# A change to a kernel

A Trainium2 kernel in raw Bass. Each change is traced through the code before it is run; then its result is given, and at the end why.

## The inputs

From the reference program:

~~~python
D_MODEL = 1024
BATCH = 1
SEQ = 512
DEPTH = 1
DEC_BATCH = 8
DEC_SEQ = 4
PAST_LEN = 2048
PAGE_SIZE = 128
POOL_WINDOWS = (2, 4, 8, 16)
N_POOL_GROUPS = len(POOL_WINDOWS)
POOL_GROUP = D_MODEL // 8
POOL_WIDTH = N_POOL_GROUPS * POOL_GROUP
POOL_BUF = max(POOL_WINDOWS) - 1
N_HEADS = 8
N_KV_HEADS = 2
HEAD_DIM = 64
GROUP = N_HEADS // N_KV_HEADS
Q_WIDTH = N_HEADS * HEAD_DIM
KV_WIDTH = N_KV_HEADS * HEAD_DIM
WINDOW = 128
ROPE_THETA = 10000.0
N_BRANCH = 2
IN_WIDTH = POOL_WIDTH + Q_WIDTH + 2 * KV_WIDTH + N_BRANCH * D_MODEL
D_FF = ((8 * D_MODEL // 3 + 127) // 128) * 128
ALPHA = (2.0 * DEPTH) ** 0.25
BETA = (8.0 * DEPTH) ** -0.25
LN_EPS = 1e-5
NEG_INF = -1e30
kernel_name = "hybrid_pool_swa_macaron_deepnorm_step"
_drawn_inputs = setup_inputs
def setup_inputs(seed: int = 0) -> dict:
    key = jax.random.key(seed)
    ks = jax.random.split(key, 32)
    f32 = jnp.float32
    wb = min(WINDOW, PAST_LEN)
    def nrm(k, shape, scale):
        return jax.random.normal(k, shape, f32) * scale
    L = DEPTH
    return {
        "x_prompt": nrm(ks[0], (BATCH, SEQ, D_MODEL), 1.0),
        "x_sample": nrm(ks[1], (DEC_BATCH, DEC_SEQ, D_MODEL), 1.0),
        "cache_pool_u": nrm(ks[2], (L, DEC_BATCH, POOL_BUF, POOL_WIDTH), 1.0),
        "cache_k_win": nrm(ks[3], (L, DEC_BATCH, wb, N_KV_HEADS, HEAD_DIM), 1.0),
        "cache_v_win": nrm(ks[4], (L, DEC_BATCH, wb, N_KV_HEADS, HEAD_DIM), 1.0),
        "w_in": nrm(ks[5], (L, D_MODEL, IN_WIDTH), D_MODEL ** -0.5),
        "pool_w_grp": nrm(ks[6], (L, N_POOL_GROUPS, POOL_GROUP, POOL_GROUP), POOL_GROUP ** -0.5),
        "pool_scale": 1.0 + nrm(ks[7], (L, POOL_WIDTH), 0.1),
        "attn_sinks": nrm(ks[8], (L, N_HEADS), 0.5),
        "w_pool_out": nrm(ks[9], (L, POOL_WIDTH, D_MODEL), POOL_WIDTH ** -0.5),
        "w_attn_out": nrm(ks[10], (L, Q_WIDTH, D_MODEL), Q_WIDTH ** -0.5),
        "w_out": nrm(ks[11], (L, D_MODEL, D_MODEL), BETA * D_MODEL ** -0.5),
        "ffn1_w1": nrm(ks[12], (L, D_MODEL, D_FF), D_MODEL ** -0.5),
        "ffn1_w3": nrm(ks[13], (L, D_MODEL, D_FF), D_MODEL ** -0.5),
        "ffn1_w2": nrm(ks[14], (L, D_FF, D_MODEL), BETA * D_FF ** -0.5),
        "ffn2_w1": nrm(ks[15], (L, D_MODEL, D_FF), D_MODEL ** -0.5),
        "ffn2_w3": nrm(ks[16], (L, D_MODEL, D_FF), D_MODEL ** -0.5),
        "ffn2_w2": nrm(ks[17], (L, D_FF, D_MODEL), BETA * D_FF ** -0.5),
        "ln1_g": 1.0 + nrm(ks[18], (L, D_MODEL), 0.02),
        "ln1_b": nrm(ks[19], (L, D_MODEL), 0.02),
        "ln2_g": 1.0 + nrm(ks[20], (L, D_MODEL), 0.02),
        "ln2_b": nrm(ks[21], (L, D_MODEL), 0.02),
        "ln3_g": 1.0 + nrm(ks[22], (L, D_MODEL), 0.02),
        "ln3_b": nrm(ks[23], (L, D_MODEL), 0.02),
    }
def setup_inputs(seed=0):
    import zlib
    import numpy as np
    out = dict(_drawn_inputs(seed))
    spreads = {}
    factors = {'attn_sinks': 48.981,
     'ln1_g': 2.865,
     'ln1_b': 2.783,
     'ln2_g': 7.78,
     'ln2_b': 16.409,
     'ln3_g': 22.589,
     'ln3_b': 23.235}
    for name, (base, spread) in spreads.items():
        noise = np.random.default_rng([zlib.crc32(name.encode()), seed]).standard_normal(out[name].shape)
        drawn = base * np.exp(spread * noise) if base else spread * noise
        out[name] = __import__('jax').numpy.asarray(drawn.astype(out[name].dtype))
    for name, factor in factors.items():
        out[name] = (out[name] * factor).astype(out[name].dtype)
    return out
~~~

## The kernel

This version passes the check below. Parts that the changes do not touch are left out, as marked.

~~~python
from contextlib import ExitStack
import numpy as np
import concourse.bass as bass
from concourse import mybir
P = 128
D = 1024
KD = D // P
SEQ = 512
DB, DS = 8, 4
NS = DB * DS
T = SEQ + NS
C = T // 2
PAST = 2048
FF = 2816
KF = FF // P // 2
POOLW = 512
WINDOWS = (2, 4, 8, 16)
NG = len(WINDOWS)
BUF = 15
SEG = BUF + DS
LINE = BUF + SEQ + DB * SEG
H, KV, HD = 8, 2, 64
GQ = H // KV
WIN = 128
NBLK = SEQ // WIN
CTXK = DB * WIN
SKEYS = CTXK + NS
QOFF, KOFF = POOLW, POOLW + H * HD
VOFF, GOFF = KOFF + KV * HD, KOFF + 2 * KV * HD
ALPHA = 2.0 ** 0.25
EPS = 1e-5
THETA = 10000.0
NEG = -1e30
SLOTS = 4
RAWS = 4
LAG = 2
UP, DOWN = 2 * KF, KD
MIX1 = 42
FFN_UNITS = 2 * (UP + DOWN)
MIX_BASE = FFN_UNITS
WO_BASE = MIX_BASE + MIX1
FFN2_BASE = WO_BASE + KD
UNITS = FFN2_BASE + FFN_UNITS
F32 = mybir.dt.float32
F32R = mybir.dt.float32r
ALU = mybir.AluOpType
ACT = mybir.ActivationFunctionType
AX = mybir.AxisListType
U_V, U_K, U_Q, U_GA, U_PA, U_GB = 4, 5, 6, 10, 18, 26
TOK_TILES = [(0, 128, 0), (128, 128, 0), (256, 16, 0), (272, 128, 1), (400, 112, 1), (512, 32, 1)]
STAGES = {1: ["poolctx"], 1.5: ["kctx"], 6: ["uout"], 8: ["vkout"], 9: ["grp0"], 10: ["S0"], 10.5: ["grp1"],
          11.5: ["S1"], 12.5: ["T0"], 13.5: ["PV0"], 14: ["S2"], 15: ["T1"], 16: ["PV1"], 16.5: ["S3"], 17: ["T2"],
          18: ["PV2"], 19: ["Sa"], 20: ["Sb"], 21: ["T3"], 22.5: ["PV3"], 24: ["Ta"], 25: ["Tb"], 27: ["PVs"]}
POOLED_AT = {7: (3, 2), 8: (1, 0)}
EXP_AT = [10.5, 12, 14.5, 17, 21]
DIVIDE_AT = [11.5, 13, 15, 18, 23]
GROUPS = {"grp0": (0, 1), "grp1": (2, 3)}
ROUNDS = [name for step in sorted(STAGES) for name in STAGES[step]]
READS = {"poolctx": NG, "kctx": 2, "uout": 2, "grp0": 4, "grp1": 4, "vkout": 4, "Sa": 3, "Sb": 3, "Ta": 3, "Tb": 3,
         "T0": 2, "PVs": 1}
READS |= {f"S{n}": 4 for n in range(NBLK)} | {f"T{n}": 4 for n in range(1, NBLK)} | {f"PV{n}": 1 for n in range(NBLK)}
def freed(name):
    return sum(READS[r] for r in ROUNDS[:ROUNDS.index(name) + 1])
def freed_before(name):
    return freed(name) - READS[name]
def written(name):
    return ROUNDS.index(name) + 1
def is_proj(m):
    return U_PA <= m < U_GB or m >= U_GB and (m - U_GB) % 2 == 1
def program(nc, a, out):
    ctx = ExitStack()
    with ctx:
        def sb(name, shape, dt=F32, where=None):
            return (where or ctx).enter_context(nc.sbuf_tensor(name, shape, dt))
        def sem(name):
            return ctx.enter_context(nc.semaphore(name))
        act_hi = sb("act_hi", [P, KD, T], F32R)
        act_lo = sb("act_lo", [P, KD, T], F32R)
        y = sb("y", [P, KD, T])
        ring_hi = sb("ring_hi", [P, SLOTS, KD, P], F32R)
        ring_lo = sb("ring_lo", [P, SLOTS, KD, P], F32R)
        raw = sb("raw", [P, RAWS, KD, P])
        band = sb("band", [P, 2 * WIN])
        smask = sb("smask", [P, SKEYS])
        ident = sb("ident", [P, P])
        mean_w = sb("mean_w", [P, P + 1])
        inv_cnt = sb("inv_cnt", [P, NG, max(WINDOWS)])
        vecs = sb("vecs", [P, VEC_ROWS])
        ln_gb = vecs[:, 0:6 * KD].rearrange("p (i k) -> p i k", i=6)
# ... lines 90 to 102 left out
        MAX, NEG_MAX, SINK, SUM, DEN, REC = range(6)
# ... lines 104 to 111 left out
        with ExitStack() as mix_mem:
            m1 = sb("m1", [P, KD, T], F32, mix_mem)
            with ExitStack() as early_mem:
                cos_sin = sb("cos_sin", [P, 2, T], F32, early_mem)
                vT = sb("vT", [P, T], F32, early_mem)
                grp_w = sb("grp_w", [P, NG, P], F32, early_mem)
            att_lo = sb("att_lo", [P, GQ, T], F32R, mix_mem)
            with ExitStack() as q_mem:
                qT = sb("qT", [P, GQ, T], F32, q_mem)
            att_hi = sb("att_hi", [P, GQ, T], F32R, mix_mem)
            with ExitStack() as win_mem:
                wins = sb("wins", [P, NG + 2, LINE], F32, win_mem)
            with ExitStack() as branch_mem:
                pz_hi = sb("pz_hi", [P, NG, T], F32R, branch_mem)
                pz_lo = sb("pz_lo", [P, NG, T], F32R, branch_mem)
                p1 = sb("p1", [P, H * 2 * WIN], F32, branch_mem)
                with ExitStack() as line_mem:
                    line = sb("line", [P, NG, LINE], F32, line_mem)
                pT = sb("pT", [P, 4 * LINE], F32, branch_mem)
                kT = sb("kT", [P, T], F32, branch_mem)
                vN = sb("vN", [P, NBLK + 1, P], F32, branch_mem)
                kctxT = sb("kctxT", [P, CTXK], F32, branch_mem)
                vctx = sb("vctx", [P, DB, P], F32, branch_mem)
                u_new = sb("u_new", [P, NG, NS], F32, branch_mem)
                q_new = sb("q_new", [P, GQ * NS], F32, branch_mem)
            m_hi = sb("m_hi", [P, KD, T], F32R, mix_mem)
            m_lo = sb("m_lo", [P, KD, T], F32R, mix_mem)
        kctx = [m1[:, i, 0:4 * WIN].rearrange("p (b n) -> p b n", n=P) for i in range(2)]
        rows_k = p0[:, 2 * POOLW:2 * POOLW + 2 * P].rearrange("p (a n) -> p a n", a=2)
        scaled = p1[:, 0:3 * T].rearrange("p (g t) -> p g t", g=3)
        uctx = p1[:, 0:POOLW]
        rows_u = p0[:, 0:2 * POOLW].rearrange("p (a n) -> p a n", a=2)
        psum = ctx.enter_context(nc.psum_tensor("psum", [P, 8, 512], F32))
# ... lines 145 to 180 left out
        z_done = sem("z_done")
        poolz_done = sem("poolz_done")
        m_done = [sem(f"m_done{c}") for c in range(2)]
        att_mm = sem("att_mm")
        att_free = sem("att_free")
# ... lines 186 to 193 left out
        def tok(c):
            return slice(c * C, c * C + C)
        def unit_kind(u):
            for base in (0, FFN2_BASE):
                if base <= u < base + FFN_UNITS:
                    return KD if (u - base) % (UP + DOWN) < UP else KF
            m = u - MIX_BASE
            return NG if m < MIX1 and is_proj(m) else KD
        def bank_of(u, c):
            if MIX_BASE <= u < FFN2_BASE:
                return 2 * c + u % 2
            return 4 * c + u % ring_of(u)
        def ring_of(u):
            return 2 if MIX_BASE - DOWN <= u < FFN2_BASE or u >= UNITS - DOWN else 4
        def stat_bank(l, c):
            return 7 if c else (2, 4, 2)[l]
        def sq_slot(c, o):
            return 4 * c + (o if o < 4 else 1 + (o - 4) % 3)
        def splits(b, s, upto=DOWN + LAG - 2):
            if b + DOWN not in (MIX_BASE, FFN2_BASE, UNITS):
                return [b + s + 2]
            if b + DOWN == UNITS:
                return [b + s + 2] if s + 2 < DOWN else []
            if s < DOWN:
                return [b + s + 2]
            return [] if s == DOWN else [b + DOWN + 2, b + DOWN + 3][:upto - DOWN - LAG + 3]
        SQ_OPS = KD - 2
        def sq_op(l, o):
            return SQ_OPS * l + max(o - 1, 1)
        def y_before(l):
            return (DOWN, 2 * DOWN, 4 * DOWN)[l]
        @block.sync
        def _(sp):
            def w_tiles(w, k0, kn):
                return w[0, k0 * P:(k0 + kn) * P, :].rearrange("(k p) n -> p k n", p=P)
            def load(slot, src, kn, cols):
                first = kn // 2 if kn <= KD else KD
                sp.dma_start(raw[:, slot, 0:first, :], src[:, 0:first, cols]).then_inc(raw_in[slot], 16)
                dst = raw[:, slot, first:kn, :] if kn <= KD else ext_raw[:, slot, :, :]
                sp.dma_start(dst, src[:, first:kn, cols]).then_inc(raw_in[slot], 16)
            def raw_free(u):
                if not isinstance(u, int) or u >= RAWS:
                    sp.wait_ge(lo_done, u - (RAWS - 1))
            def ffn_loads(base, w1, w3, w2):
                w1k, w3k = w_tiles(w1, 0, KD), w_tiles(w3, 0, KD)
                for half in range(2):
# ... lines 240 to 251 left out
                    with sp.Fori(0, DOWN // 4) as o:
                        for n in range(4):
                            raw_free(o * 4 + (b + UP + n))
                            load((b + UP + n) % RAWS, w2k, KF, bass.ds(o * (4 * P) + n * P, P))
            for i, (t0, n, _) in enumerate(TOK_TILES):
                src = a["x_prompt"][0, t0:t0 + n, :] if t0 < SEQ else a["x_sample"].rearrange("b t d -> (b t) d")
                sp.dma_start(xin[0:n, i, :], src).then_inc(x_in[i], 16)
# ... lines 259 to 263 left out
            win_k = w_tiles(a["w_in"], 0, KD)
            wpo_k = w_tiles(a["w_pool_out"], 0, NG)
            wo_k = w_tiles(a["w_out"], 0, KD)
            first_cols = [g * P for g in reversed(range(NG))] + [VOFF, KOFF]
            for m in range(MIX1):
                u = MIX_BASE + m
                slot = u % RAWS
                raw_free(u)
                o = (m - U_GB) // 2 if m >= U_GB else m - (U_PA if m >= U_PA else U_GA)
                if m < U_Q:
                    load(slot, win_k, KD, slice(first_cols[m], first_cols[m] + P))
                elif m < U_GA:
                    for kv in range(KV):
                        c0 = QOFF + kv * GQ * HD + (m - U_Q) * HD
                        sp.dma_start(raw[:, slot, :, kv * HD:(kv + 1) * HD],
                                     win_k[:, :, c0:c0 + HD]).then_inc(raw_in[slot], 16)
                elif not is_proj(m):
                    c0 = GOFF + (m >= U_GB) * D + o * P
                    load(slot, win_k, KD, slice(c0, c0 + P))
                elif m < U_GB:
                    load(slot, wpo_k, NG, slice(o * P, o * P + P))
                else:
                    for kv in range(KV):
                        src = a["w_attn_out"][0, kv * GQ * HD:(kv + 1) * GQ * HD, o * P:o * P + P]
                        sp.dma_start(raw[kv * HD:(kv + 1) * HD, slot, 0:GQ, :],
                                     src.rearrange("(j d) n -> d j n", d=HD)).then_inc(raw_in[slot], 16)
            for o in range(KD):
                raw_free(WO_BASE + o)
                load((WO_BASE + o) % RAWS, wo_k, KD, slice(o * P, o * P + P))
            ffn_loads(FFN2_BASE, a["ffn2_w1"], a["ffn2_w3"], a["ffn2_w2"])
            for i, (t0, n, _) in enumerate(TOK_TILES):
                sp.wait_ge(yout_done, 2 * min(i + 1, 3) + max(i - 2, 0))
                if i >= 3:
                    sp.wait_ge(yout_v_done, i - 2)
                dst = out["y_prompt"][0, t0:t0 + n, :] if t0 < SEQ else out["y_sample"].rearrange("b t d -> (b t) d")
                sp.dma_start(dst, xin[0:n, i, :]).then_inc(stored, 16)
            sp.wait_ge(stored, 16 * len(TOK_TILES))
            sp.wait_ge(side_stored, 16 * SIDE_STORES)
        @block.gpsimd
        def _(pool):
            pool.wait_ge(x_in[-1], 16)
            for i, name in enumerate(("ln1_g", "ln1_b", "ln2_g", "ln2_b", "ln3_g", "ln3_b")):
                pool.dma_start(p0[i * KD:(i + 1) * KD, 0:P], a[name][0].rearrange("(k p) -> k p", p=P)) \
                    .then_inc(vec_in, 16)
# ... lines 308 to 314 left out
            assert len(loads) == CONST_DMAS
            for dst, src in loads:
                pool.dma_start(dst, src, allow_slow_non_contiguous=True).then_inc(consts_in, 16)
            def norm_sums(l, c, o):
                if 1 <= o < KD - 1:
# ... lines 320 to 328 left out
                for k in range(1 if o == 3 else o, o + 1) if 3 <= o < KD - 1 else ():
                    pool.wait_ge(sq_done[c], sq_op(l, k))
                    if k > 1:
                        pool.wait_ge(sqsum_done[c], (KD - 2) * l + k - 1)
                    total = sq[:, 4 * c, :]
                    pool.tensor_tensor(total, total, sq[:, sq_slot(c, k), :], ALU.add).then_inc(sqsum_done[c], 1)
            def all_norm_sums(l):
                for s in range(DOWN + LAG):
                    norm_sums(l, 0, s)
                    norm_sums(l, 1, s - LAG)
# ... lines 339 to 342 left out
            all_norm_sums(0)
            pool.wait_ge(mm_done[0], FFN_UNITS)
            pool.wait_ge(mm_done[1], FFN_UNITS)
            pool.memset(line[:, :, 0:BUF], 0.0).then_inc(win_step, 1)
            pool.dma_start(uctx[0:DB * BUF, :], a["cache_pool_u"][0].rearrange("b t w -> (b t) w")) \
                .then_inc(mixer_in, 16)
            for i in range(2):
                pool.dma_start(kctx[i], a["cache_k_win"][0, 4 * i:4 * i + 4].rearrange("b t h d -> t b (h d)")) \
                    .then_inc(mixer_in, 16)
            pool.dma_start(vctx[:, :, :], a["cache_v_win"][0].rearrange("b t h d -> t b (h d)")).then_inc(mixer_in, 16)
            pool.dma_start(inv_cnt[:, :, :], a["c_inv_cnt"]).then_inc(mixer_in, 16)
            pool.dma_start(cos_sin[:, :, :], a["c_cos_sin"]).then_inc(mixer_in, 16)
            pool.dma_start(grp_w[:, :, :], a["pool_w_grp"][0].rearrange("g c d -> c g d")).then_inc(mixer_in, 16)
            pool.wait_ge(att_free, freed("poolctx"))
            steps = 1
            for n, g in enumerate(reversed(range(NG))):
                for c in range(2):
                    pool.wait_ge(evac[c], MIX_BASE + n + 1)
                pool.wait_ge(win_step, steps)
                if n:
                    pool.wait_ge(win_done, n)
                src = line[:, g, :]
                for i in range(g + 1):
                    sh = 1 << i
                    lo = 2 * sh - 1
                    if i:
                        pool.wait_ge(win_step, steps)
                    dst = wins[:, g if i == g else NG + i % 2, :]
                    ins = pool.tensor_tensor(dst[:, lo:LINE], src[:, lo:LINE], src[:, lo - sh:LINE - sh], ALU.add)
                    ins.then_inc(win_done if i == g else win_step, 1)
                    steps += i < g
                    src = dst
            pool.wait_ge(att_free, freed("uout"))
            pool.dma_start(out["pool_u_prompt"][0, 0], rows_u[0:BUF, 0, :]).then_inc(side_stored, 16)
            for b in range(DB):
                pool.dma_start(out["pool_u_sample"][0, b, BUF - DS:BUF], rows_u[b * DS:(b + 1) * DS, 1, :]) \
                    .then_inc(side_stored, 16)
            pool.wait_ge(att_free, freed("vkout"))
            for name, row in (("k_win_prompt", rows_k[:, 0, :]), ("v_win_prompt", vN[:, NBLK - 1, :])):
                pool.dma_start(out[name][0, 0].rearrange("t h d -> t (h d)"), row).then_inc(side_stored, 16)
            for name, row in (("k_win_sample", rows_k[0:NS, 1, :]), ("v_win_sample", vN[0:NS, NBLK, :])):
                for b in range(DB):
                    pool.dma_start(out[name][0, b, WIN - DS:WIN].rearrange("t h d -> t (h d)"),
                                   row[b * DS:(b + 1) * DS]).then_inc(side_stored, 16)
            all_norm_sums(1)
            all_norm_sums(2)
        @block.scalar
        def _(act):
            def split(u, kn, at=None):
                s, r = (u if at is None else at) % SLOTS, (u if at is None else at) % RAWS
                act.wait_ge(raw_in[r], u * (32 // RAWS) + (32 - r * (32 // RAWS)))
                if at is not None or u >= SLOTS:
                    act.wait_ge(mm_done[1], u - (SLOTS - 1))
                n = min(kn, KD)
                ins = act.activation(ring_hi[:, s, 0:n, :], raw[:, r, 0:n, :], ACT.Copy)
                if kn > KD:
                    ins = act.activation(ext_hi[:, s, :, :], ext_raw[:, r, :, :], ACT.Copy)
                ins.then_inc(hi_done, 1)
            def norm_beside(l, c, o):
                if o == 2:
                    act.wait_ge(shift_mm[c], l + 1)
                    act.activation(stat[:, c, :], psum[:, stat_bank(l, c), 0:C], ACT.Copy, scale=D / (2.0 * P)) \
                        .then_inc(shift_done[c], 1)
                    if c == 0:
                        act.activation(table[:, l:l + 1], mean_w[:, P:P + 1], ACT.Sqrt)
                if o >= 3:
                    for k in (2, 3) if o == 3 else (o,):
                        act.wait_ge(dev_done[c], sq_op(l, k))
                        x = sq[:, 4 * c:4 * c + 3, :] if k == 2 else sq[:, sq_slot(c, k), :]
                        act.activation(x, x, ACT.Square).then_inc(sq_done[c], 1)
            def norm_std(l, c):
                act.wait_ge(var_done[c], l + 1)
                act.activation(stat[:, c, :], stat[:, c, :], ACT.Sqrt, bias=mean_w[:, P:P + 1]) \
                    .then_inc(std_done[c], 1)
            def norm_affine(l, c):
                for i in range(KD // 2):
# ... lines 419 to 424 left out
                    if l < 2:
                        act.wait_ge(aff_step, KD * (2 * l + c) + 2 * i + 2)
                        ins = act.activation(act_hi[:, 2 * i:2 * i + 2, tok(c)], y[:, 2 * i:2 * i + 2, tok(c)],
                                             ACT.Copy)
                    ins.then_inc(aff_done[c], 1)
            def through(u, c, func, at=None, scale=1.0):
                act.wait_ge(mm_done[c], u + 1)
                act.wait_ge(evac[c], u)
                act.activation(tmp_a[:, c, :], psum[:, bank_of(u if at is None else at, c), 0:C], func, scale=scale) \
                    .then_inc(evac[c], 1)
            def residual(u, c, n, scale):
                if n:
                    act.wait_ge(y_done[c], n)
                through(u, c, ACT.Copy, scale=scale)
            def ffn(l, base, y_n):
                for half in range(2):
                    b = base + half * (UP + DOWN)
                    def up_step(s, u, kn):
                        if s % 2 == 0 and s < UP:
                            through(u, 0, ACT.Silu, at=b + s)
                        if s % 2 == 0 and s >= LAG:
                            through(u - LAG, 1, ACT.Silu, at=b + s - LAG)
                        if kn:
                            split(u + 2, kn, at=b + s + 2)
# ... lines 449 to 462 left out
                    if l == 0 and half == 0:
                        act.wait_ge(turn_done, len(TOK_TILES) + 1)
                        act.activation(vecs[:, :], psum[:, VEC_BANK, 0:VEC_ROWS], ACT.Copy).then_inc(vecs_done, 1)
                    for s in range(DOWN + LAG):
                        if s < DOWN:
# ... lines 468 to 480 left out
                    y_n += DOWN
            for i, (t0, n, _) in enumerate(TOK_TILES):
                act.wait_ge(turn_done, i + 1)
                for h in range(2):
                    ins = act.activation(y[:, 4 * h:4 * h + 4, t0:t0 + n],
                                         psum[:, in_bank(i) + h, 0:4 * n].rearrange("p (o t) -> p o t", o=4), ACT.Copy)
                ins.then_inc(turn_read, 1)
                if i in (2, 5):
                    act.wait_ge(turn_read, i + 1)
                    for k in range(KD // 2):
                        pair = slice(2 * k, 2 * k + 2)
                        act.activation(act_hi[:, pair, tok(i // 3)], y[:, pair, tok(i // 3)], ACT.Copy) \
                            .then_inc(in_hi_done, 1)
                        if k == 0:
# ... lines 495 to 499 left out
            def epilogue(m, c):
                u = MIX_BASE + m
                bank = bank_of(u, c)
                if m < U_V:
                    act.wait_ge(mm_done[c], u + 1)
                    act.wait_ge(evac[c], u)
                    n = C if c == 0 else SEQ - C
                    ins = act.activation(line[:, NG - 1 - m, BUF + c * C:BUF + c * C + n], psum[:, bank, 0:n], ACT.Copy)
                    if c == 1:
                        seg = line[:, NG - 1 - m, BUF + SEQ:LINE].rearrange("p (b s) -> p b s", s=SEG)[:, :, BUF:SEG]
                        act.activation(seg, psum[:, bank, n:C].rearrange("p (b s) -> p b s", s=DS), ACT.Copy)
                        ins = act.activation(u_new[:, NG - 1 - m, :], psum[:, bank, n:C], ACT.Copy)
                    ins.then_inc(evac[c], 1)
                elif m == U_V:
                    act.wait_ge(mm_done[c], u + 1)
                    act.wait_ge(evac[c], u)
                    act.activation(vT[:, tok(c)], psum[:, bank, 0:C], ACT.Copy).then_inc(evac[c], 1)
                elif U_GA <= m < U_PA:
                    act.wait_ge(mm_done[c], u + 1)
                    act.wait_ge(evac[c], u)
                    act.activation(m1[:, m - U_GA, tok(c)], psum[:, bank, 0:C], ACT.Sigmoid).then_inc(evac[c], 1)
                elif m >= U_GB and not is_proj(m):
                    through(u, c, ACT.Sigmoid)
            def copy_out(dst, src):
                act.activation(dst, src, ACT.Copy).then_inc(att_free, 1)
            def att_copies(name):
                act.wait_ge(att_mm, written(name))
                if name == "poolctx":
                    segs = line[:, :, BUF + SEQ:LINE].rearrange("p g (b s) -> p g b s", s=SEG)
                    for g in range(NG):
                        copy_out(segs[:, g, :, 0:BUF],
                                 psum[:, 4, g * P:g * P + DB * BUF].rearrange("p (b s) -> p b s", s=BUF))
                elif name == "kctx":
                    for h in range(2):
                        copy_out(kctxT[:, 512 * h:512 * h + 512], psum[:, 5 + h, :])
                elif name == "uout":
                    copy_out(rows_u[0:BUF, 0, :], psum[0:BUF, 4, :])
                    copy_out(rows_u[0:NS, 1, :], psum[0:NS, 5, :])
                elif name == "vkout":
                    copy_out(vN[:, 0:NBLK, :], psum[:, 4, :].rearrange("p (n d) -> p n d", d=P))
                    copy_out(vN[0:NS, NBLK, :], psum[0:NS, 5, 0:P])
                    copy_out(rows_k[:, 0, :], psum[:, 6, 0:P])
                    copy_out(rows_k[0:NS, 1, :], psum[0:NS, 7, 0:P])
                elif name in GROUPS:
                    for i, g in enumerate(GROUPS[name]):
                        prod = psum[:, 4 + 2 * i:6 + 2 * i, 0:C]
                        if g >= 3:
                            act.wait_ge(poolz_done, g - 2)
                        act.activation(scaled[:, g % 3, :].rearrange("p (c t) -> p c t", c=2), prod, ACT.Copy,
                                       scale=pscale[:, g:g + 1]).then_inc(att_free, 1)
                        act.activation(pz_hi[:, g, :].rearrange("p (c t) -> p c t", c=2), prod, ACT.Copy,
                                       scale=pscale[:, g:g + 1]).then_inc(att_free, 1)
                elif name in ("Ta", "Tb"):
                    k0 = (name == "Tb") * (DB + 1) * P
                    for h in range(2):
                        copy_out(pT[:, k0 + 512 * h:k0 + 512 * h + 512], psum[:, 4 + h, :])
                    copy_out(pT[0:NS, k0 + CTXK:k0 + CTXK + P], psum[0:NS, 6, 0:P])
                elif name[0] == "T":
                    for b in range(2 if name == "T0" else 0, 4):
                        copy_out(pT[:, b * 512:(b + 1) * 512], psum[:, 4 + b, :])
            def exps(i):
                act.wait_ge(neg_done, i + 1)
                st = soft[:, i % 2]
                if i == NBLK:
                    parts = [(p0[:, kv * SKEYS:(kv + 1) * SKEYS], kv) for kv in range(KV)]
                else:
                    pb = (p0, p1)[i % 2][:, 0:H * 2 * WIN].rearrange("p (h k) -> p h k", h=H)
                    parts = [(pb[:, h, (WIN if i == 0 else 0):2 * WIN], h) for h in range(H)]
                for part, h in parts:
                    act.activation(part, part, ACT.Exp, bias=st[:, NEG_MAX, h:h + 1], accum_out=st[:, SUM, h:h + 1])
                act.activation(st[:, SINK, 0:len(parts)], st[:, SINK, 0:len(parts)], ACT.Exp).then_inc(exp_done, 1)
            def beside(at):
                for name in STAGES.get(at, []):
                    if name in ("poolctx", "kctx", "uout", "vkout", *GROUPS) or name[0] == "T":
                        att_copies(name)
                if at in EXP_AT:
                    exps(EXP_AT.index(at))
# ... lines 577 to 602 left out
            norm_std(2, 1)
            for i, (t0, n, c) in enumerate(TOK_TILES):
                if i == 3:
                    norm_affine(2, 1)
                act.wait_ge(turn_done, len(TOK_TILES) + i + 2)
                for h in range(1 if c else 2):
                    act.activation(xin[0:n, i, 512 * h:512 * h + 512], psum[0:n, out_bank(i) + h, :], ACT.Copy) \
                        .then_inc(yout_done, 1)
        @block.vector
        def _(dve):
            steps = [0]
            def step(ins):
                ins.then_inc(v_step, 1)
                steps[0] += 1
                dve.wait_ge(v_step, steps[0])
            def split(u, kn, at=None):
                s, r = (u if at is None else at) % SLOTS, (u if at is None else at) % RAWS
                dve.wait_ge(hi_done, u + 1)
                n = min(kn, KD)
                ins = dve.tensor_tensor(ring_lo[:, s, 0:n, :], raw[:, r, 0:n, :], ring_hi[:, s, 0:n, :], ALU.subtract)
                if kn > KD:
                    ins = dve.tensor_tensor(ext_lo[:, s, :, :], ext_raw[:, r, :, :], ext_hi[:, s, :, :], ALU.subtract)
                ins.then_inc(lo_done, 1)
            def hidden(u, c, n, f, at):
# ... lines 627 to 637 left out
                dve.wait_ge(hid_hi_done[c], n + 1)
                dve.tensor_tensor(lo, v, hi, ALU.subtract).then_inc(hid_done[c], 1)
            def residual(u, c, o, factor):
                dve.wait_ge(evac[c], u + 1)
                dve.scalar_tensor_tensor(out=y[:, o, tok(c)], in0=y[:, o, tok(c)], scalar=factor,
                                         in1=tmp_a[:, c, :], op0=ALU.mult, op1=ALU.add).then_inc(y_done[c], 1)
            def deviation(l, c, o):
                if o < 3:
                    return
                for k in (2, 3) if o == 3 else (o,):
                    dve.wait_ge(y_done[c], y_before(l) + k + 1)
                    if k == 2:
# ... lines 650 to 652 left out
                        dve.tensor_tensor(sq[:, 4 * c:4 * c + 3, :], y[:, 0:3, tok(c)],
                                          stat[:, c:c + 1, :].broadcast_to([P, 3, C]), ALU.subtract) \
                            .then_inc(dev_done[c], 1)
                    else:
                        if k > 3:
                            dve.wait_ge(sqsum_done[c], (KD - 2) * l + k - 3)
                        dve.tensor_tensor(sq[:, sq_slot(c, k), :], y[:, k, tok(c)], stat[:, c, :], ALU.subtract) \
                            .then_inc(dev_done[c], 1)
            def norm_center(l, c):
                dve.wait_ge(stats_done[c], l + 1)
                bank = stat_bank(l, c)
                s = stat[:, c, :]
                step(dve.tensor_tensor(s, psum[:, bank, 0:C], s, ALU.subtract))
                step(dve.tensor_tensor(s, s, s, ALU.mult))
                dve.tensor_tensor(s, psum[:, bank ^ 1, 0:C], s, ALU.subtract).then_inc(var_done[c], 1)
                mean = psum[:, bank:bank + 1, 0:C].broadcast_to([P, 4, C])
                for i in range(2):
                    half = y[:, 4 * i:4 * i + 4, tok(c)]
                    ins = dve.tensor_tensor(half, half, mean, ALU.subtract)
                ins.then_inc(center_done[c], 1)
            def norm_reciprocal(l, c):
                dve.wait_ge(std_done[c], l + 1)
                dve.reciprocal(stat[:, c, :], stat[:, c, :]).then_inc(rec_done[c], 1)
            def norm_scale(l, c):
# ... lines 677 to 679 left out
                for i in range(KD // 2 + 1):
# ... lines 681 to 683 left out
                    if i and l < 2:
                        dve.wait_ge(aff_done[c], (KD // 2) * l + i)
                        pair = slice(2 * i - 2, 2 * i)
                        dve.tensor_tensor(act_lo[:, pair, tok(c)], y[:, pair, tok(c)], act_hi[:, pair, tok(c)],
                                          ALU.subtract).then_inc(act_ready[c], 1)
            def split_act(c):
                for i in range(KD // 2):
                    dve.wait_ge(in_hi_done, KD // 2 * c + i + 1)
                    hi, v = act_hi[:, 2 * i:2 * i + 2, tok(c)], y[:, 2 * i:2 * i + 2, tok(c)]
                    dve.tensor_tensor(act_lo[:, 2 * i:2 * i + 2, tok(c)], v, hi, ALU.subtract).then_inc(act_ready[c], 1)
                    if i == 0:
                        split(3 * c, KD)
# ... lines 696 to 698 left out
                    def up_step(s, u, n, kn, f=None):
                        f = s // 2 if f is None else f
                        if s % 2 == 1 and s < UP:
                            hidden(u, 0, n, f, b + s)
                        if s % 2 == 1 and s >= LAG:
                            hidden(u - LAG, 1, n - 1, f - 1, b + s - LAG)
                        if kn:
                            split(u + 2, kn, at=b + s + 2)
# ... lines 707 to 741 left out
            ffn(0, 0, 0)
            def rotate(u, c, dst):
                dve.wait_ge(mm_done[c], u + 1)
                dve.wait_ge(evac[c], u)
# ... lines 746 to 753 left out
                step(ins)
                dve.tensor_tensor(dst, tmp_v[:, c, :], tmp_r, ALU.add).then_inc(evac[c], 1)
            def epilogue(m, c):
                u = MIX_BASE + m
# ... lines 758 to 764 left out
                            .then_inc(q_new_done, 1)
                elif is_proj(m):
                    dve.wait_ge(mm_done[c], u + 1)
                    dve.wait_ge(evac[c], u)
                    prod = psum[:, bank_of(u, c), 0:C]
                    if m < U_GB:
                        gate = m1[:, m - U_PA, tok(c)]
                        dve.tensor_tensor(gate, prod, gate, ALU.mult) \
                            .then_inc(evac[c], 1)
                        return
                    o = (m - U_GB) // 2
                    if o:
                        dve.wait_ge(m_done[c], o)
                    dve.tensor_tensor(tmp_v[:, c, :], prod, tmp_a[:, c, :], ALU.mult).then_inc(evac[c], 1)
                    dve.wait_ge(evac[c], u + 1)
                    step(dve.tensor_tensor(tmp_v[:, c, :], tmp_v[:, c, :], m1[:, o, tok(c)], ALU.add))
                    step(dve.tensor_copy(m_hi[:, o, tok(c)], tmp_v[:, c, :]))
                    dve.tensor_tensor(m_lo[:, o, tok(c)], tmp_v[:, c, :], m_hi[:, o, tok(c)], ALU.subtract) \
                        .then_inc(m_done[c], 1)
            def pooled(g):
                n = NG - 1 - g
                if n == 0:
                    dve.wait_ge(att_mm, written("uout"))
                    dve.wait_ge(mixer_in, 16 * MIXER_DMAS)
                else:
                    dve.wait_ge(z_done, n)
                dve.wait_ge(win_done, n + 1)
                total = wins[:, g, :]
                head, tail = slice(BUF, BUF + max(WINDOWS)), slice(BUF + max(WINDOWS), LINE)
                step(dve.tensor_tensor(scratch, total[:, head], inv_cnt[:, g, :], ALU.mult))
                dve.tensor_tensor(line[:, g, head], scratch, line[:, g, head], ALU.subtract)
                dve.scalar_tensor_tensor(out=line[:, g, tail], in0=total[:, tail], scalar=1.0 / WINDOWS[g],
                                         in1=line[:, g, tail], op0=ALU.mult, op1=ALU.subtract).then_inc(z_done, 1)
            def grouped(name):
                for g in GROUPS[name]:
                    dve.wait_ge(att_free, freed_before(name) + 2 * (g - GROUPS[name][0]) + 2)
                    dve.tensor_tensor(pz_lo[:, g, :], scaled[:, g % 3, :], pz_hi[:, g, :], ALU.subtract) \
                        .then_inc(poolz_done, 1)
            def scores(name):
                dve.wait_ge(att_mm, written(name))
                if name in ("Sa", "Sb"):
                    i, kv = NBLK, "ab".index(name[1])
                    if kv == 0:
                        dve.wait_ge(att_mm, written("T2"))
                    for n, (bank, k0, kn) in enumerate(((4, 0, 512), (5, 512, 512), (6, CTXK, NS))):
                        dve.scalar_tensor_tensor(out=p0[:, kv * SKEYS + k0:kv * SKEYS + k0 + kn],
                                                 in0=psum[:, bank, 0:kn], scalar=HD ** -0.5,
                                                 in1=smask[:, k0:k0 + kn], op0=ALU.mult, op1=ALU.add) \
                            .then_inc(att_free, 1)
                    if kv == 0:
                        return
                    pb, hn, sink = p0[:, 0:KV * SKEYS].rearrange("p (h k) -> p h k", h=KV), KV, sinks_s
                else:
                    i = int(name[1])
                    if i == 0:
                        dve.wait_ge(side_stored, 16 * SIDE_STORES)
                    k0 = WIN if i == 0 else 0
                    pb = (p0, p1)[i % 2][:, 0:H * 2 * WIN].rearrange("p (h k) -> p h k", h=H)[:, :, k0:2 * WIN]
                    hn, sink = H, sinks
                    mask = band[:, k0:2 * WIN].rearrange("p (a k) -> p a k", a=1).broadcast_to([P, 2, 2 * WIN - k0])
                    for b in range(4):
                        src = psum[:, 4 + b, :].rearrange("p (h k) -> p h k", h=2)[:, :, k0:2 * WIN]
                        dve.scalar_tensor_tensor(out=pb[:, 2 * b:2 * b + 2, :], in0=src, scalar=HD ** -0.5, in1=mask,
                                                 op0=ALU.mult, op1=ALU.add).then_inc(att_free, 1)
                dve.wait_ge(att_free, freed(name))
                st = soft[:, i % 2]
                step(dve.tensor_reduce(st[:, MAX, 0:hn], pb, AX.X, ALU.max))
                step(dve.tensor_tensor(st[:, MAX, 0:hn], st[:, MAX, 0:hn], sink[:, 0:hn], ALU.max))
                dve.tensor_scalar(st[:, NEG_MAX, 0:hn], st[:, MAX, 0:hn], -1.0, None, ALU.mult)
                dve.tensor_tensor(st[:, SINK, 0:hn], sink[:, 0:hn], st[:, MAX, 0:hn], ALU.subtract) \
                    .then_inc(neg_done, 1)
            def divide(i):
# ... lines 837 to 849 left out
            def attended(name):
                dve.wait_ge(att_mm, written(name))
                if name == "PVs":
                    t0, n = SEQ, NS
                else:
                    t0, n = int(name[2]) * WIN, WIN
                o = psum[:, 4, 0:GQ * n].rearrange("p (j t) -> p j t", j=GQ)
                step(dve.tensor_copy(att_hi[:, :, t0:t0 + n], o))
                dve.tensor_tensor(att_lo[:, :, t0:t0 + n], o, att_hi[:, :, t0:t0 + n], ALU.subtract) \
                    .then_inc(att_free, 1)
            def beside(at):
                for name in STAGES.get(at, []):
                    if name in GROUPS:
                        grouped(name)
                    elif name[0] == "S":
                        scores(name)
                    elif name[0:2] == "PV":
                        attended(name)
                for g in POOLED_AT.get(at, ()):
                    pooled(g)
                if at in DIVIDE_AT:
                    divide(DIVIDE_AT.index(at))
            for s in range(MIX1 + LAG):
                if s < MIX1:
# ... lines 874 to 902 left out
            norm_scale(2, 1)
            for i, (t0, n, c) in enumerate(TOK_TILES):
                if c:
                    dve.wait_ge(turn_done, len(TOK_TILES) + i + 2)
                    dve.tensor_copy(xin[0:n, i, 512:1024], psum[0:n, out_bank(i) + 1, :]).then_inc(yout_v_done, 1)
        @block.tensor
        def _(pe):
            def weights(s, k, hi):
                if k < KD:
                    return (ring_hi if hi else ring_lo)[:, s, k, :]
                return (ext_hi if hi else ext_lo)[:, s, k - KD, :]
# ... lines 914 to 928 left out
            def act_wait(l, c):
                return lambda k: pe.wait_ge(act_ready[c], (KD // 2) * l + k // 2 + 1) if k % 2 == 0 else None
            def shift(l, c):
                pe.wait_ge(fsum_done[c], (KD - 2) * l + 1)
                pe.wait_ge(consts_in, 16 * CONST_DMAS)
                pe.matmul(psum[:, stat_bank(l, c), 0:C], mean_w[:, 0:P], fsum[:, c, :], start=True, stop=True) \
                    .then_inc(shift_mm[c], 1)
            def stats(l, c):
                bank = stat_bank(l, c)
                pe.wait_ge(shift_done[c], l + 1)
                pe.wait_ge(fsum_done[c], (KD - 2) * (l + 1))
                pe.matmul(psum[:, bank, 0:C], mean_w[:, 0:P], fsum[:, c, :], start=True, stop=False)
                pe.wait_ge(sqsum_done[c], (KD - 2) * (l + 1))
                pe.matmul(psum[:, bank ^ 1, 0:C], mean_w[:, 0:P], sq[:, 4 * c, :], start=True, stop=False)
                pe.wait_ge(y_done[c], y_before(l) + KD)
                pe.matmul(psum[:, bank, 0:C], mean_w[:, 0:P], y[:, KD - 1, tok(c)], start=False, stop=True)
                pe.wait_ge(sq_done[c], sq_op(l, KD - 1))
                pe.matmul(psum[:, bank ^ 1, 0:C], mean_w[:, 0:P], sq[:, sq_slot(c, KD - 1), :], start=False,
                          stop=True).then_inc(stats_done[c], 1)
# ... lines 948 to 951 left out
                    def up(s, u, c):
                        ready = act_wait(act_l, c) if isinstance(u, int) and u == base else None
                        part(u, c, KD, act_hi, act_lo, at=s, ready=ready)
                    def up_static(s, c):
                        part(b + s, c, KD, act_hi, act_lo, ready=act_wait(act_l, c) if fresh and s == 0 else None)
# ... lines 957 to 980 left out
                    def hid_wait(c):
                        return lambda k: pe.wait_ge(hid_done[c], hid_n + k + 1)
# ... lines 983 to 997 left out
            def turn_in(i):
                t0, n, _ = TOK_TILES[i]
                pe.wait_ge(x_in[i], 16)
                if i >= 3:
                    pe.wait_ge(turn_read, i - 2)
                for o in range(KD):
                    ins = pe.transpose(psum[:, in_bank(i) + o // 4, (o % 4) * n:(o % 4 + 1) * n],
                                       xin[0:n, i, o * P:(o + 1) * P], ident[0:n, 0:n])
                ins.then_inc(turn_done, 1)
            def turn_out(i, t0, n, c):
                if c == 0:
                    pe.wait_ge(evac[i // 2], UNITS)
                if i >= 3:
                    pe.wait_ge(yout_done, 2 * (i - 3) + 2)
                for o in range(KD):
                    if o % 2 == 0:
                        pe.wait_ge(aff_done[c], KD + o // 2 + 1)
                    ins = pe.transpose(psum[0:n, out_bank(i) + o // 4, (o % 4) * P:(o % 4 + 1) * P],
                                       y[:, o, t0:t0 + n], ident[:, :])
                ins.then_inc(turn_done, 1)
# ... lines 1018 to 1021 left out
            def attend(name):
                if name == "kctx":
                    pe.wait_ge(var_done[1], 1)
                elif name != ROUNDS[0]:
                    pe.wait_ge(att_free, freed_before(name))
                if name == "poolctx":
                    pe.wait_ge(evac[1], FFN_UNITS)
                    pe.wait_ge(mixer_in, 16 * MIXER_DMAS)
                    for g in range(NG):
                        ins = pe.transpose(psum[:, 4, g * P:g * P + DB * BUF], uctx[0:DB * BUF, g * P:(g + 1) * P],
                                           ident[0:DB * BUF, 0:DB * BUF])
                elif name == "kctx":
                    for b in range(DB):
                        ins = pe.transpose(psum[:, 5 + b // 4, (b % 4) * P:(b % 4 + 1) * P], kctx[b // 4][:, b % 4, :],
                                           ident[:, :])
                elif name == "uout":
                    for c in range(2):
                        pe.wait_ge(evac[c], MIX_BASE + NG)
                    for g in range(NG):
                        pe.transpose(psum[0:BUF, 4, g * P:(g + 1) * P], line[:, g, SEQ:SEQ + BUF], ident[:, :])
                        ins = pe.transpose(psum[0:NS, 5, g * P:(g + 1) * P], u_new[:, g, :], ident[:, :])
                elif name == "vkout":
                    for c in range(2):
                        pe.wait_ge(evac[c], MIX_BASE + U_K + 1)
                    for n in range(NBLK):
                        pe.transpose(psum[:, 4, n * P:(n + 1) * P], vT[:, n * WIN:(n + 1) * WIN], ident[:, :])
                    pe.transpose(psum[0:NS, 5, 0:P], vT[:, SEQ:T], ident[:, :])
                    pe.transpose(psum[:, 6, 0:P], kT[:, SEQ - WIN:SEQ], ident[:, :])
                    ins = pe.transpose(psum[0:NS, 7, 0:P], kT[:, SEQ:T], ident[:, :])
                elif name in GROUPS:
                    pe.wait_ge(z_done, NG)
                    for i, g in enumerate(GROUPS[name]):
                        z = line[:, g, :]
                        w = grp_w[:, g, :]
                        n = SEQ - C
                        seg = z[:, BUF + SEQ:LINE].rearrange("p (b s) -> p b s", s=SEG)[:, :, BUF:SEG]
                        pe.matmul(psum[:, 4 + 2 * i, 0:C], w, z[:, BUF:BUF + C], start=True, stop=True)
                        pe.matmul(psum[:, 5 + 2 * i, 0:n], w, z[:, BUF + C:BUF + SEQ], start=True, stop=True)
                        ins = pe.matmul(psum[:, 5 + 2 * i, n:C], w, seg, start=True, stop=True)
                elif name in ("Sa", "Sb"):
                    kv = "ab".index(name[1])
                    h = slice(kv * HD, (kv + 1) * HD)
                    q = q_new[h, :]
                    pe.wait_ge(q_new_done, 1)
                    pe.matmul(psum[:, 4, :], q, kctxT[h, 0:512], start=True, stop=True)
                    pe.matmul(psum[:, 5, :], q, kctxT[h, 512:1024], start=True, stop=True)
                    ins = pe.matmul(psum[:, 6, 0:NS], q, kT[h, SEQ:T], start=True, stop=True)
                elif name[0] == "S":
                    n = int(name[1])
                    if n in (0, 2):
                        pe.wait_ge(evac[n // 2], MIX_BASE + U_GA)
                    k0 = WIN if n == 0 else 0
                    keys = slice((n - 1) * WIN + k0, (n + 1) * WIN)
                    for kv in range(KV):
                        h = slice(kv * HD, (kv + 1) * HD)
                        for j in range(GQ):
                            at = (j % 2) * 2 * WIN
                            ins = pe.matmul(psum[:, 4 + 2 * kv + j // 2, at + k0:at + 2 * WIN],
                                            qT[h, j, n * WIN:(n + 1) * WIN], kT[h, keys], start=True, stop=True)
                elif name in ("Ta", "Tb"):
# ... lines 1082 to 1114 left out
            def mix_part(m, c):
                u = MIX_BASE + m
                if not is_proj(m):
                    part(u, c, KD, act_hi, act_lo, ready=act_wait(1, c) if m == 0 else None)
                elif m < U_GB:
                    if m == U_PA:
                        pe.wait_ge(poolz_done, NG)
                    part(u, c, NG, pz_hi, pz_lo)
                else:
                    if m == U_GB + 1:
                        pe.wait_ge(att_free, freed("PVs" if c else "PV2"))
                    part(u, c, NG, att_hi, att_lo)
            def beside(at):
                for name in STAGES.get(at, []):
                    attend(name)
# ... lines 1130 to 1137 left out
                def m_wait(c):
                    return lambda k: pe.wait_ge(m_done[c], k + 1)
# ... lines 1140 to 1150 left out
            ffn(2, FFN2_BASE, 2, 2 * KF)
            for i, (t0, n, c) in enumerate(TOK_TILES):
                turn_out(i, t0, n, c)
VEC_BANK = (UP + 1) % 4
def in_bank(i):
    return 2 + 2 * (i % 3)
def out_bank(i):
    return 2 * (i % 3)
CONST_DMAS = 4 + GQ
MIXER_DMAS = 7
VEC_DMAS = 7
VEC_ROWS = 6 * KD + NG
SIDE_STORES = 3 + 1 + DB + 2 + 2 * DB
def constants():
    f = np.float32
    tok_pos = np.concatenate([np.arange(SEQ), PAST + np.tile(np.arange(DS), DB)]).astype(f)
# ... lines 1167 to 1181 left out
INS = ["x_prompt", "x_sample", "cache_pool_u", "cache_k_win", "cache_v_win", "w_in", "pool_w_grp", "pool_scale",
       "attn_sinks", "w_pool_out", "w_attn_out", "w_out", "ffn1_w1", "ffn1_w3", "ffn1_w2", "ffn2_w1", "ffn2_w3",
       "ffn2_w2", "ln1_g", "ln1_b", "ln2_g", "ln2_b", "ln3_g", "ln3_b"]
OUTS = {"y_prompt": (1, SEQ, D), "y_sample": (DB, DS, D), "pool_u_prompt": (1, 1, BUF, POOLW),
# ... lines 1186 to 1188 left out
def kernel(**inputs):
    import concourse.bacc as bacc
    from concourse.bass_utils import run_bass_kernel_spmd
    nc = bacc.Bacc("TRN2", target_bir_lowering=False, num_devices=1)
    arrays = {name: np.ascontiguousarray(inputs[name]) for name in INS}
    arrays.update(constants())
    a = {name: nc.dram_tensor(f"in_{name}", v.shape, F32, kind="ExternalInput").ap() for name, v in arrays.items()}
    out = {name: nc.dram_tensor(f"out_{name}", shape, F32, kind="ExternalOutput").ap() for name, shape in OUTS.items()}
    program(nc, a, out)
    r = run_bass_kernel_spmd(nc, [{f"in_{name}": v for name, v in arrays.items()}], core_ids=[0])
    return tuple(r.results[0][f"out_{name}"] for name in OUTS)
~~~

## The check

Each version is built for the chip and then run in the instruction-level simulator with its race detector on. The run must end, and the outputs must be finite and agree with the reference within bounds. A version can fail by a data race, a semaphore race, a deadlock, NaN or inf, wrong values, a read of memory that it has not written, or a refusal by the build. The simulator fills memory that was never written with NaN and refuses most reads of bytes that still belong to an earlier tile. The race detector takes semaphore waits and drains, with what follows from them, as order. Queue order serves between TensorE's matmuls and transposes, except in the row-tile case below; on another engine it does not order a compute instruction's write after an earlier compute instruction's read, whatever the distance. It also counts as data races, when nothing orders them, two engines on one PSUM bank and 32-partition quadrant, reads included; two matmuls from different row tiles of one tiling mode into one bank and quadrant; and two Pool instructions in which different Q7 cores both read or both write the same 16 partitions, the cores being counted from each operand's start partition. A wait on an engine's compute instruction covers its earlier compute instructions. Most reads of SBUF or PSUM bytes last written under another tensor's name are refused, padding included.

## Change 1, to the kernel above

~~~diff
--- before.py
+++ after.py
@@ -53,8 +53,8 @@
           18: ["PV2"], 19: ["Sa"], 20: ["Sb"], 21: ["T3"], 22.5: ["PV3"], 24: ["Ta"], 25: ["Tb"], 27: ["PVs"]}
 POOLED_AT = {7: (3, 2), 8: (1, 0)}
 EXP_AT = [10.5, 12, 14.5, 17, 21]
-DIVIDE_AT = [11.5, 13, 15, 18, 23]
-GROUPS = {"grp0": (0, 1), "grp1": (2, 3)}
+DIVIDE_AT = [11, 13, 15, 18, 23]
+GROUPS = {"grp0": (3, 2), "grp1": (1, 0)}
 ROUNDS = [name for step in sorted(STAGES) for name in STAGES[step]]
 READS = {"poolctx": NG, "kctx": 2, "uout": 2, "grp0": 4, "grp1": 4, "vkout": 4, "Sa": 3, "Sb": 3, "Ta": 3, "Tb": 3,
          "T0": 2, "PVs": 1}
@@ -543,9 +543,10 @@
                 elif name in GROUPS:
                     for i, g in enumerate(GROUPS[name]):
                         prod = psum[:, 4 + 2 * i:6 + 2 * i, 0:C]
-                        if g >= 3:
-                            act.wait_ge(poolz_done, g - 2)
-                        act.activation(scaled[:, g % 3, :].rearrange("p (c t) -> p c t", c=2), prod, ACT.Copy,
+                        slot = (NG - 1 - g) % 3
+                        if g == 0:
+                            act.wait_ge(poolz_done, 1)
+                        act.activation(scaled[:, slot, :].rearrange("p (c t) -> p c t", c=2), prod, ACT.Copy,
                                        scale=pscale[:, g:g + 1]).then_inc(att_free, 1)
                         act.activation(pz_hi[:, g, :].rearrange("p (c t) -> p c t", c=2), prod, ACT.Copy,
                                        scale=pscale[:, g:g + 1]).then_inc(att_free, 1)
@@ -796,9 +797,9 @@
                 dve.scalar_tensor_tensor(out=line[:, g, tail], in0=total[:, tail], scalar=1.0 / WINDOWS[g],
                                          in1=line[:, g, tail], op0=ALU.mult, op1=ALU.subtract).then_inc(z_done, 1)
             def grouped(name):
-                for g in GROUPS[name]:
-                    dve.wait_ge(att_free, freed_before(name) + 2 * (g - GROUPS[name][0]) + 2)
-                    dve.tensor_tensor(pz_lo[:, g, :], scaled[:, g % 3, :], pz_hi[:, g, :], ALU.subtract) \
+                for i, g in enumerate(GROUPS[name]):
+                    dve.wait_ge(att_free, freed_before(name) + 2 * i + 2)
+                    dve.tensor_tensor(pz_lo[:, g, :], scaled[:, (NG - 1 - g) % 3, :], pz_hi[:, g, :], ALU.subtract) \
                         .then_inc(poolz_done, 1)
             def scores(name):
                 dve.wait_ge(att_mm, written(name))
@@ -1049,8 +1050,8 @@
                     pe.transpose(psum[:, 6, 0:P], kT[:, SEQ - WIN:SEQ], ident[:, :])
                     ins = pe.transpose(psum[0:NS, 7, 0:P], kT[:, SEQ:T], ident[:, :])
                 elif name in GROUPS:
-                    pe.wait_ge(z_done, NG)
                     for i, g in enumerate(GROUPS[name]):
+                        pe.wait_ge(z_done, NG - g)
                         z = line[:, g, :]
                         w = grp_w[:, g, :]
                         n = SEQ - C
~~~

### Trace

1. The diff, hunk by hunk.
- Hunk 1: `DIVIDE_AT[0]` goes from 11.5 to 11, so `divide(0)` runs half a step earlier on VectorE. `GROUPS` becomes grp0 = (3, 2), grp1 = (1, 0). `ROUNDS` and `READS` are unchanged.
- Hunk 2 (ScalarE `att_copies`): the `scaled` slot is `(NG - 1 - g) % 3`; the `poolz_done` wait is now `>= 1` at g == 0. Touches `scaled` (a view of `p1`), `pz_hi`, banks 4 to 7.
- Hunk 3 (VectorE `grouped`): the `att_free` target uses `i`; the read slot follows hunk 2.
- Hunk 4 (TensorE `attend`): `wait_ge(z_done, NG)` before the loop is replaced by `wait_ge(z_done, NG - g)` per group.

2. Counts of `att_free`. ROUNDS begin poolctx 4, kctx 2, uout 2, vkout 4, grp0 4, S0 4, grp1 4, S1 4. Running totals: 4, 6, 8, 12, 16, 20, 24, 28. So `freed_before("grp0")` = 12 and `freed_before("grp1")` = 20. In `grouped`, grp0 waits for 14 (g=3) and 16 (g=2); grp1 waits for 22 (g=1) and 24 (g=0). Each group gives two ScalarE increments, `scaled` then `pz_hi`, so the values fall on the `pz_hi` copy of the right group. Can other increments meet them? The S0 increments (17 to 20) come from VectorE itself after `grouped("grp0")`, and S1's follow `grouped("grp1")`. Beside VectorE's own 17 to 20, only ScalarE feeds these waits.

3. Slots of `scaled`. g=3 takes slot 0, g=2 slot 1, g=1 slot 2, g=0 slot 3 % 3 = 0. Writer and reader use the same formula. `poolz_done` reaches 1 on the subtraction for g=3, the reader of slot 0. The only reuse is g=0 over g=3, and `act.wait_ge(poolz_done, 1)` stands before it. Slot 2 is first written at g=1. The final count is still 4 for `pe.wait_ge(poolz_done, NG)`.

4. `z_done` per group. `POOLED_AT = {7: (3, 2), 8: (1, 0)}`, so `pooled` increments to 1 for g=3, 2 for g=2, 3 for g=1, 4 for g=0. The new waits are 1, 2 in grp0 and 3, 4 in grp1, each equal to the increment for `line[:, g, tail]`. The head write of `line[:, g, head]` precedes it on VectorE, and the check lets a wait cover earlier instructions of the engine. The matmuls read only `line[:, g, :]` and `grp_w[:, g, :]`; `grp_w` is covered by the `mixer_in` wait in poolctx on TensorE. Banks 4 to 7 are freed by `pe.wait_ge(att_free, freed_before(name))` = 12 or 20. The reads of `line` hold.

5. What else did the removed `z_done >= 4` order? The allocations: `with ExitStack() as win_mem: wins = sb(...)` closes, and `branch_mem` then opens with `pz_hi`, `pz_lo`, `p1`, with nothing allocated between, so they start at the address `wins` started at. LINE = 15 + 512 + 8·19 = 679 elements, 2716 B. `wins` is 6 × 2716 = 16296 B per partition. Rows:
- g0: 0 to 2716
- g1: 2716 to 5432
- g2: 5432 to 8148
- g3: 8148 to 10864
- scratch 4: 10864 to 13580
- scratch 5: 13580 to 16296

`pz_hi` is 4 × 544 × 4 = 8704 B, with g0 at 0 to 2176, g1 to 4352, g2 4352 to 6528, g3 6528 to 8704. `pz_lo` follows at 8704 to 17408, with g3 at 15232 to 17408 and g2 at 13056 to 15232. `p1` starts at 17408, past `wins`, so `scaled` is clear of it. In the old code every write of `pz_hi` followed `att_mm` of grp0, which followed `z_done >= 4`, hence all reads and writes of `wins`.

6. New order for grp0, g=3. ScalarE writes `pz_hi[:, 3, :]`, bytes 6528 to 8704, over the end of wins row 2 and the start of row 3. `att_copies` starts with `act.wait_ge(att_mm, written(name))`. The increment of `att_mm` lies in the omitted end of `attend`; the printed `ins` is the last matmul of the round, behind `z_done >= 2`. That covers `pooled(3)` and `pooled(2)`, and through `dve.wait_ge(win_done, n + 1)` = 2 the Pool writes of rows 2 and 3. Pool's later steps (g=1: scratch 4, then row 1; g=0: row 0) do not touch these bytes. This write is ordered.

7. grp0, g=2. ScalarE writes `pz_hi[:, 2, :]`, bytes 4352 to 6528. Bytes 4352 to 5432 belong to wins row 1, elements 409 to 678. Row 1 is written by Pool at n=2 (`dst = wins[:, g ...]`, columns 3 to LINE, `win_done` to 3) and read by `pooled(1)` as `total[:, tail]`, columns 31 to 678, `z_done` to 3. Is the ScalarE write ordered after these? Its chain in the printed lines:
- `att_mm` of grp0 rests on `z_done >= 2` and `att_free >= 12`. Increments 1 to 12 are all ScalarE's `copy_out`.
- ScalarE's `epilogue` waits on `evac` and `mm_done` could carry VectorE progress. On VectorE, `pooled(1)` runs in `beside(8)`. For ScalarE at `beside(9)` to follow it, an `evac` increment issued by VectorE after `beside(8)` would be needed. Units m=5 to 9 are evacuated by VectorE's `rotate`; ScalarE's next own epilogue is m = U_GA = 10, after step 9, and its last one before is m=4.
- ScalarE's `split(u)` waits on `mm_done[1] >= u - 3`, a TensorE point several units back; TensorE's waits on VectorE there lie in `part`.

The loops of the mixer and `part` are left out. TensorE at `beside(9)` has probably waited for weights split by VectorE for units up to about 9, which VectorE splits two steps earlier, before `beside(8)`; its bank waits trail likewise by two units. No printed line places `pooled(1)` before the write. The pair ScalarE write of `pz_hi[:, 2]` against VectorE read of `wins[:, 1, tail]` (and Pool's write of it) is unordered as printed.

8. Writes of `pz_lo`. They are on VectorE at step 9, after `pooled(0)` in the queue, which waited for `win_done >= 4`, so Pool's scratch rows are finished. `pz_lo[:, 3]` and `[:, 2]` lie over rows 4 and 5 only, which VectorE never reads. `pz_lo[:, 0]` (8704 to 10880) lies over row 3, read by `pooled(3)`, ordered by `z_done` waits. In grp1 `z_done >= 4` precedes the copies of `pz_hi[:, 1]` and `[:, 0]`. These close.

9. `divide(0)` at 11. ScalarE's `exps(0)` stands at 10.5 after `att_copies("grp1")`, which needs only `poolz_done >= 1` from step 9. VectorE at 11 waits for an event issued at 10.5, which depends on `neg_done` from step 10; no cycle appears. It now precedes `scores("S1")` at 11.5, which writes `p1` and `soft[:, 1]`, while round 0 uses `p0` and `soft[:, 0]`. The body of `divide` is left out.

10. Weighing. Counts, slots and banks agree. The fault is in step 7: the weakened `z_done` wait lets `pz_hi[:, 2, :]` be written over wins row 1 with no printed order after `pooled(1)` or Pool's write of that row. The detector's report of an unordered write is likely. An omitted wait in `part` could supply the order. Forecast: a data race.

Verdict before the run: it fails with a data race (chance of passing: 24 in 100).

### Result

The version failed with a data race.

~~~text
RaceCondition: Single-core race (core 0)
WRITE(pz_hi) without proper synchronization with prior op READ(wins) which is DVE instruction #344, but this WRITE is only synchronized with DVE instructions through #328.
Prior Instruction I-3173 : DVE TensorScalarPtr out=[dt.float32@line_set+710:[[2716, 128], [1, 648]]] in=[dt.float32@wins_set+710:[[4074, 128], [1, 648]], 0.25, dt.float32@line_set+710:[[2716, 128], [1, 648]]] op0=AluOpType.mult reverse0=False op1=AluOpType.subtract reverse1=False apply_transpose=False is_tensor_scalar_addr=False is_scalar_tensor_tensor=True is_tensor_tensor_scan=False negate_second_output=False  update:S[z_done]++1
Current Instruction I-1622 : ACT Activation out=[dt.float32r@pz_hi_set+1088:[[2176, 128], [1, 544]]] in=[dt.float32@psum_set+3072:[[4096, 128], [512, 2], [1, 272]], 0, dt.float32@vecs_set+50:[[52, 128], [1, 1]], 0] func=ActivationFunctionType.Copy  update:S[att_free]++1
~~~

## Trying a fix

Step 7 found it. `pz_hi_set+1088` is g=2, and `wins_set+710` is row 1 (679) from column 31, scaled by 0.25 = 1/WINDOWS[1], in `pooled(1)`. ScalarE needs `z_done >= 3` before that copy; waiting there leaves TensorE's per-group waits intact.

~~~diff
--- before.py
+++ after.py
@@ -547,4 +547,6 @@
                         if g == 0:
                             act.wait_ge(poolz_done, 1)
+                        if g == 2:
+                            act.wait_ge(z_done, 3)
                         act.activation(scaled[:, slot, :].rearrange("p (c t) -> p c t", c=2), prod, ACT.Copy,
                                        scale=pscale[:, g:g + 1]).then_inc(att_free, 1)
~~~

The third `z_done` follows both reads of wins row 1 and, through `win_done >= 3`, Pool's write. `pz_hi[:, 3]` needs only 2, and grp1 already has 4. The original kernel made ScalarE wait indirectly for 4 at this round, so no new cycle should arise, and no counter gains an increment. The remaining risk is the earlier `divide(0)`, whose body is left out, with the fault possibly hidden behind the first report. A pass is likely. Chance of passing: 86 in 100.

The patched version passed the check.

The run confirms that this wait clears the report without exposing a second fault in the check; the patched version was not run on a chip. It is a cure: `pooled(1)` and, through `win_done >= 3`, Pool's write of row 1 now precede the copy. The wait also holds back g=2's `scaled` copy, which lies clear of `wins`; it could stand between the two activations. The earlier `divide(0)` was not tested alone.

## Why change 1 failed

The rule is the check's: a write by one engine to bytes that another engine reads, here under an older name, must be ordered by semaphore waits or drains and what follows from them, and the order of steps in the code gives no such order.

The first kernel's `pe.wait_ge(z_done, NG)` supplied it. `att_mm` of grp0 came after it, so all `pz_hi` copies came after all four `pooled` calls.

A chip is exposed too (not run): the Trainium skill, "Trainium Architecture — The Big Picture", says that engines are ordered only by semaphores, so a copy that lands before `pooled(1)` has read row 1 could corrupt group 1's sums.

The trace in hindsight. Step 7 decided it, on the byte map of step 5. Step 8 has one false phrase: `pz_lo` writes "are on VectorE at step 9"; those of g=1 and g=0 come at 10.5. Its conclusion stands. Step 9 is false where it says that `att_copies("grp1")` "needs only `poolz_done >= 1`": it also waits for `att_mm` of grp1, which rests on `att_free >= 20` and `z_done >= 4`; ScalarE's grp0 copies and VectorE's `pooled` and S0 work give these by step 10, so still no cycle appears.

Step 6 rested on the omitted `att_mm` increment, step 7 on `part` and the mixer loops, step 9 on `divide`. The message settles the doubt about `part`: the write is synchronized through DVE #328, the read is #344. Pool's write of row 1, the second pair in step 7, is not reported; the patched version orders it too, since `pooled(1)` waits for `win_done >= 3`. The patched version keeps `divide(0)` at 11, and it passed.

To carry over. When one wait is split into per-group waits, check what else it ordered besides the operands read next: map the byte ranges of tensors allocated over a freed one, and find, for each write that the old wait held back, the readers and writers of those bytes under the old name on every engine.
